# A change to a kernel

A Trainium2 kernel in raw Bass. Each change is traced through the code before it is run; then its result is given, and at the end why.

## The inputs

From the reference program:

~~~python
D_MODEL = 1024
BATCH = 1
SEQ = 256
DEPTH = 2
DEC_BATCH = 8
DEC_SEQ = 8
PAST_LEN = 2048
PAGE_SIZE = 128
GLA_HEADS = 4
GLA_DK = D_MODEL // 16
GLA_DV = D_MODEL // 8
GLA_LOWRANK = 16
GLA_TAU = 16.0
RET_HEADS = 4
RET_DK = D_MODEL // 16
RET_DV = D_MODEL // 8
ROPE_BASE = 10000.0
MIX_CHUNK = 32
XA_HEADS = 4
XA_DH = D_MODEL // 8
MEM_LEN = 256
D_FF = ((8 * D_MODEL // 3 + 255) // 256) * 256
CONV_W = 3
NORM_EPS = 1e-6
N_BRANCH = 3
SPLIT_SIZES = (GLA_HEADS * GLA_DK, GLA_HEADS * GLA_DK, GLA_HEADS * GLA_DV, GLA_HEADS * GLA_DV, GLA_LOWRANK,
               RET_HEADS * RET_DK, RET_HEADS * RET_DK, RET_HEADS * RET_DV, RET_HEADS * RET_DV,
               XA_HEADS * XA_DH, N_BRANCH * D_MODEL)
IN_COLS = sum(SPLIT_SIZES)
kernel_name = 'gla_retnet_memxattn_convffn_step'
~~~

The reference program's inputs, by name, type and shape:

~~~text
x_prompt: float32 [1, 256, 1024]
x_sample: float32 [8, 8, 1024]
mem_prompt: float32 [1, 256, 1024]
state_gla: float32 [2, 8, 4, 64, 128]
state_ret: float32 [2, 8, 4, 64, 128]
state_ffn_conv: float32 [2, 8, 2, 2816]
cache_mem_k: float32 [2, 8, 256, 4, 128]
cache_mem_v: float32 [2, 8, 256, 4, 128]
norm1_g: float32 [2, 1024]
w_in: float32 [2, 1024, 6672]
gla_a_up: float32 [2, 16, 256]
gla_a_b: float32 [2, 256]
gla_onorm_g: float32 [2, 512]
ret_gnorm_g: float32 [2, 512]
mem_norm_g: float32 [2, 1024]
w_mem_kv: float32 [2, 1024, 1024]
w_br_gla: float32 [2, 512, 1024]
w_br_ret: float32 [2, 512, 1024]
w_br_xa: float32 [2, 512, 1024]
b_gate: float32 [2, 3072]
w_out: float32 [2, 1024, 1024]
norm2_g: float32 [2, 1024]
w_up: float32 [2, 1024, 5632]
conv_w: float32 [2, 3, 2816]
conv_b: float32 [2, 2816]
w_down: float32 [2, 2816, 1024]
final_g: float32 [1024]
~~~

## The kernel

This version passes the check below. Parts that the changes do not touch are left out, as marked.

~~~python
import math
from contextlib import ExitStack
import concourse.bass as bass
import numpy as np
from concourse import mybir
D_MODEL, SEQ, DEPTH, DEC_BATCH, DEC_SEQ, PAST = 1024, 256, 2, 8, 8, 2048
HEADS, DK, DV, LOWRANK, CHUNK, MEM = 4, 64, 128, 16, 32, 256
D_FF, CONV_W, ROPE_BASE = 2816, 3, 10000.0
P = 128
KT_ = D_MODEL // P
NS = DEC_BATCH * DEC_SEQ
T = SEQ + NS
# ... lines 13 to 16 left out
UW = 8 * P
XSCALE = float(DV) ** -0.5
U_PAR, U_MK, U_MV, U_GA, U_XQ, U_QK, U_GV, U_RV, U_SIL, U_GATE = 0, 1, 5, 9, 10, 14, 22, 26, 30, 38
U_BR, U_OUT, U_UP1, U_DN1, U_UP2, U_DN2, UNITS = 62, 74, 82, 106, 118, 138, 148
C_N1, C_N2, C_MN, C_BG, C_CW, C_CB, C_AB, C_ON, C_GN, C_AU = 0, 8, 16, 24, 48, 114, 136, 138, 142, 146
C_CS = C_AU + 256
NPAR = C_CS + FT * 16
K_ID, K_ONE, K_CEN, K_PERM, K_MASK, K_COS, K_SIN = 0, 128, 256, 384, 512, 832, 1152
K_DQ, K_DK, K_RST, K_DE, K_BM, K_CM, NCON = 1472, 2112, 2752, 3072, 3076, 3084, 3088
def build_trunk(nc, w, x_in, mem_in, cache_k, cache_v, st_in, consts, final_g,
# ... lines 27 to 31 left out
    with ctx:
        def sb(name, shape, dt=f32):
            return ctx.enter_context(nc.sbuf_tensor(name, shape, dt))
        def sem(name):
            return ctx.enter_context(nc.semaphore(name))
        raw = sb("raw", [P, 4, UW])
        whi = sb("whi", [P, 4, UW], f32r)
        wlo = sb("wlo", [P, 2, UW], f32r)
        x = sb("x", [P, KT_, T])
        hh = sb("hh", [P, KT_, T], f32r)
        hl = sb("hl", [P, KT_, T], f32r)
        oh = sb("oh", [P, 12, T], f32r)
        ol = sb("ol", [P, 12, T], f32r)
        par = sb("par", [P, NPAR])
# ... lines 46 to 48 left out
        rmem_t = sb("rmem_t", [P, 16])
# ... lines 50 to 61 left out
        def at(o, *dims):
            n = math.prod(dims)
            v = arena[:, o:o + n]
            if len(dims) == 2:
                v = v.rearrange("p (a b) -> p a b", a=dims[0])
            if len(dims) == 3:
                v = v.rearrange("p (a b c) -> p a b c", a=dims[0], b=dims[1])
            return v
        o_qk = ar(8 * T)
# ... lines 71 to 73 left out
        memraw = at(o_v, KT_, MEM)
# ... lines 75 to 85 left out
        s0 = at(o_s + 1024, 2, 8, P)
# ... lines 87 to 93 left out
        sS = at(o_g + 9472, 512)
        zsb, tmpa, ln1 = at(o_sil, 2, T), at(o_sil + 2 * T, 2, T), at(o_sil + 4 * T, 2, T)
        bcum, eb = at(o_sil + 6 * T, 2, T), at(o_gn, 2, T)
        enb, ee = at(o_sil + 2 * T, 2, T), at(o_sil + 4 * T, 2, T)
        rt = at(o_gn + 2 * T, 2, T)
        osb, gsq, gri, of_ = at(o_gn, 2 * T), at(o_gn + 2 * T, 2 * T), at(o_ke, 2 * T), at(o_ke + 2 * T, 2 * T)
        PART = (slice(0, 2 * SEQ), slice(2 * SEQ, 2 * T))
        TOK = (slice(0, SEQ), slice(SEQ, T))
        def heads(v):
            return v.rearrange("p (e t) -> p e t", e=2)
        sq, hf = at(o_gn, 2, T), at(o_qk, 8, T)
        acc, mt = at(o_ke, 2, T), at(o_kt, 2, T)
        mf = at(o_qk, 8, T)
        AP_ = 258 + 80
        apad = [at(o_g + i * 340, 340) for i in range(2)]
        cc = [[at(o_g + 700 + (3 * i + k) * 340, 340) for k in range(3)] for i in range(2)]
        gg = [at(o_g + 2800 + i * 340, 340) for i in range(2)]
        ff, tb = at(o_g + 3500, 2, T), at(o_g + 3500 + 2 * T, 2, T)
        ident, ones, cent, perm = (con[:, k:k + P] for k in (K_ID, K_ONE, K_CEN, K_PERM))
        pb = [ctx.enter_context(nc.psum_tensor(f"bank{i}", [P, 512], f32)) for i in range(8)]
        A, C, B = pb[0:2], pb[2:4], pb[4:8]
        RB = [A[0], A[1], B[3]]
        loaded = [sem(f"unit_loaded{i}") for i in range(4)]
        hi_ready, lo_ready, unit_done = sem("hi_ready"), sem("lo_ready"), sem("unit_done")
        x_in_s, con_s, mem_s, fg_s = sem("x_loaded"), sem("consts_loaded"), sem("mem_loaded"), sem("final_g_loaded")
        cache_s = [sem(f"cache_loaded{i}") for i in range(4)]
        st_s = [sem(f"state_loaded{i}") for i in range(2)]
        out_s = {n: sem(f"stored_{n}") for n in ("mk", "mv", "pst", "sst0", "sst1", "conv", "y")}
        sq_ready, sq_used = sem("square_ready"), sem("square_summed")
        rs_ready, hf_ready, hh_ready, hl_ready = sem("rms_ready"), sem("normed_ready"), sem("normed_hi_ready"), sem("normed_lo_ready")
        mh_ready, ml_ready = sem("mem_hi_ready"), sem("mem_lo_ready")
        memk_ready, rmt_done, rmt_ready = sem("memk_ready"), sem("mem_rms_turned"), sem("mem_rms_by_row")
        evac = sem("scalar_evacuated")
        memv_ready = sem("memv_ready")
        xscore, xmax, xexp, xp_ready = sem("xscores_done"), sem("xmax_ready"), sem("xexp_ready"), sem("xprobs_ready")
        xpt, xpt_ready, xo_done, xoh, xol = sem("xprobs_turned"), sem("xprobsT_ready"), sem("xout_done"), sem("xout_hi"), sem("xout_lo")
        xk_used, xv_used, xst = sem("cache_k_used"), sem("cache_v_used"), sem("sample_scoresT_ready")
        z_done, ln_ready, b_ready, eb_ready = sem("z_done"), sem("ln_ready"), sem("cumsum_ready"), sem("decays_ready")
        rot_done, rot_used, ke_ready, qd_ready = sem("rot_done"), sem("rot_used"), sem("kend_ready"), sem("qdkd_ready")
        v_ready, kt_done, kt_ready, ktm_ready, ktc_ready = (sem(n) for n in ("v_ready", "kendT_done", "kendT_ready", "kendT_of_batches", "kendT_of_chunks"))
        up_done, sc_done, scm_ready, s_ready = sem("chunk_updates_done"), sem("scores_done"), sem("scores_masked"), sem("states_ready")
        o_done, us_done, snew = sem("o_done"), sem("sample_updates_done"), sem("sample_states_new")
        osb_ready, xc_done, gsq_ready, gss_done, gsr_ready = sem("o_copied"), sem("o_centred"), sem("o_squared"), sem("o_square_summed"), sem("o_rms_ready")
        of_ready, ohr, olr = sem("o_final"), sem("o_hi_ready"), sem("o_lo_ready")
        sig_ready, sil_ready = sem("sigmoid_ready"), sem("silu_ready")
        br_used, mg_ready, mgh, mgl = sem("branch_products_used"), sem("merged_ready"), sem("merged_hi"), sem("merged_lo")
        x_ready = sem("x_updated")
        ap_ready = sem("a_scaled")
# ... lines 142 to 147 stand in the diff
        ACT_PER, DVE_PER = PER["act"], PER["dve"]
        act_n, dve_n = [0], [0]
        block = ctx.enter_context(nc.Block())
        @block.sync
        def _(sp):
            sp.dma_start(con[:, 0:K_MASK], consts[:, 0:K_MASK]).then_inc(mat_s, 16)
            for j in range(2):
                sp.dma_start(memraw[:, 4 * j:4 * j + 4, :], mem_in[:, 4 * j:4 * j + 4, :]).then_inc(mem0_s[j], 16)
# ... lines 156 to 163 left out
            with sp.Fori(1, DEPTH * UNITS // 4) as i:
                for s in range(4):
                    src = w[sp.snap(i * 4 + s)]
                    sp.wait_ge(hi_ready, i * 4 + s - 3)
                    sp.wait_ge(lo_ready, i * 4 + s - 3)
                    sp.dma_start(raw[:, s, :], src).then_inc(loaded[s], 16)
        @block.gpsimd
        def _(pool):
            def lo(u, s, l, iv=0):
                pool.wait_ge(hi_ready, l * UNITS + iv + u + 1)
                pool.wait_ge(unit_done, l * UNITS + iv + u - 1)
                pool.tensor_tensor(out=wlo[:, s % 2, :], in0=raw[:, s, :], in1=whi[:, s, :].bitcast(f32),
                                   op=ALU.subtract).then_inc(lo_ready, 1)
# ... lines 177 to 182 stand in the diff
                lo(2, 2, l)
                lo(3, 3, l)
                with pool.Fori(1, UNITS // 4) as i:
                    for s in range(4):
                        lo(s, s, l, i * 4)
        @block.scalar
        def _(act):
            l = [0]
            def link(ins):
                act_n[0] += 1
                ins.then_inc(act_c, 1)
                return ins
            def wait_chain():
                act.wait_ge(act_c, l[0] * ACT_PER + act_n[0])
            def hi(u, iv=0):
                s = u % 4
                act.wait_ge(loaded[s], (l[0] * UNITS + iv + (u - s)) * 4 + 16)
                if not (isinstance(iv, int) and iv + u < 4):
                    act.wait_ge(unit_done, l[0] * UNITS + iv + u - 3)
                nc.scalar.activation(whi[:, s, :], raw[:, s, :], ACT.Copy).then_inc(hi_ready, 1)
            def done(u, iv=0):
                act.wait_ge(unit_done, l[0] * UNITS + iv + u + 1)
            def squares(j, base):
                act.wait_ge(sq_used, l[0] * 16 + base + j - 1)
                nc.scalar.activation(sq[:, j % 2, :], x[:, j, :], ACT.Square).then_inc(sq_ready, 1)
# ... lines 208 to 211 left out
            for j in range(KT_):
# ... lines 213 to 215 left out
                nc.scalar.activation(sq[:, j % 2, 0:MEM], memraw[:, j, :], ACT.Square).then_inc(sq_ready, 1)
            act.wait_ge(sq_used, 8)
            nc.scalar.activation(rs[:, 0:MEM], B[0][:, 0:MEM], ACT.Sqrt, bias=zp[:, 0:1], scale=1.0 / D_MODEL).then_inc(rs_ready, 1)
            act.wait_ge(x_in_s, 32)
            for j in range(4):
                act.wait_ge(sq_used, 8 + j - 1)
                nc.scalar.activation(sq[:, j % 2, :], x[:, j, :], ACT.Square).then_inc(sq_ready, 1)
            act.wait_ge(rs_ready, 1)
            act.wait_ge(prol, 3)
            act.wait_ge(rmt_done, 1)
            nc.scalar.activation(rmem_t[:, :], B[1][:, 0:16], ACT.Copy).then_inc(rmt_ready, 1)
            with act.Fori(0, DEPTH) as lv:
                l[0] = lv
                act.wait_ge(loaded[0], (lv * UNITS) * 4 + 16)
                nc.scalar.activation(par[:, :], raw[:, 0, 0:NPAR], ACT.Copy).then_inc(hi_ready, 1)
# ... lines 231 to 240 stand in the diff
                hi(3)
                for m in (6, 7):
                    act.wait_ge(x_ready, lv * 24 + 16 + m + 1)
                    squares(m, 8)
                hi(4)
                done(U_MK)
                hi(U_MK + 4)
# ... lines 248 to 252 left out
                act.dma_start(mk_out[lv], memK).then_inc(out_s["mk"], 16)
                act.wait_ge(rmt_ready, 1)
                for u in range(U_MV, U_GA):
                    done(u)
                    if u == U_GA - 1:
                        for mtile in range(2):
                            nc.scalar.activation(memV[:, mtile, :], B[mtile][:, :], ACT.Copy, scale=rmem_t[:, 8 * mtile:8 * mtile + 1]).then_inc(memv_ready, 1)
                    hi(u + 4)
                    for j in (2 * (u - U_MV), 2 * (u - U_MV) + 1):
                        act.wait_ge(hf_ready, lv * 8 + j + 1)
                        nc.scalar.activation(oh[:, j, :], hf[:, j, :], ACT.Copy).then_inc(hh_ready, 1)
                act.wait_ge(memv_ready, lv * 2 + 2)
                act.dma_start(mv_out[lv], memV).then_inc(out_s["mv"], 16)
                done(U_GA)
                nc.scalar.activation(tmpa[0:LOWRANK, 0, :], A[U_GA % 2][0:LOWRANK, 0:T], ACT.Copy).then_inc(evac, 1)
                hi(U_GA + 4)
                for h in range(4):
                    u = U_XQ + h
                    done(u)
                    nc.scalar.activation(xq[:, h, :], A[u % 2][:, 0:T], ACT.Copy).then_inc(evac, 1)
# ... lines 273 to 361 left out
                for u in (U_GV + 2, U_GV + 3):
                    done(u)
                    if u == U_RV - 1:
                        for a in range(3):
                            nc.scalar.activation(vt[:, 0, a, :], B[a][:, :], ACT.Copy).then_inc(v_ready, 1)
# ... lines 367 to 369 left out
                for u in range(U_RV, U_SIL):
                    done(u)
                    if u == U_SIL - 1:
                        for a in range(3):
                            nc.scalar.activation(vt[:, 1, a, :], RB[a][:, :], ACT.Copy).then_inc(v_ready, 1)
                    hi(u + 4)
                    for p in ((0, 1, 2), (3,), (), ())[u - U_RV]:
                        act.wait_ge(kt_done, lv * 4 + p + 1)
                        nc.scalar.activation(kT[:, p].rearrange("p a b -> p (a b)"), B[p % 3][:, 0:3 * P], ACT.Copy).then_inc(kt_ready, 1)
# ... lines 379 to 382 left out
                act.wait_ge(out_s["mk"], lv * 16 + 16)
                act.wait_ge(out_s["mv"], lv * 16 + 16)
                act.wait_ge(xol, lv * 5 + 5)
                for p in range(2):
                    act.dma_start(s0[:, p], st_in[lv, p]).then_inc(st_s[p], 16)
                def gated(u):
                    done(u)
                    if u < U_GATE:
                        i = u - U_SIL
                        nc.scalar.activation(sil[:, i, :], A[u % 2][:, 0:T], ACT.Sigmoid).then_inc(sig_ready, 1)
                    else:
                        j = u - U_GATE
                        nc.scalar.activation(G[:, j, :], A[u % 2][:, 0:T], ACT.Sigmoid,
                                             bias=par[:, C_BG + j:C_BG + j + 1]).then_inc(evac, 1)
                    hi(u + 4)
                for p in range(4):
                    u = U_SIL + 8 * p
                    gated(u)
                    gated(u + 1)
# ... lines 402 to 431 stand in the diff
                        act.dma_start(s0[:, p], st_in[lv, p + 2]).then_inc(st_s[p], 16)
                for mp in range(4):
                    for b in range(3):
                        hi_u = U_BR + 3 * mp + b
                        done(hi_u)
                        hi(hi_u + 4)
                    for mm in range(2):
                        m = 2 * mp + mm
                        act.wait_ge(mg_ready, lv * 8 + m + 1)
                        nc.scalar.activation(oh[:, m, :], mf[:, m, :], ACT.Copy).then_inc(mgh, 1)
                for m in range(KT_):
# ... lines 443 to 446 left out
                    nc.scalar.activation(hh[:, m, :], x[:, m, :], ACT.Copy, scale=par[:, C_N2 + m:C_N2 + m + 1]).then_inc(hh_ready, 1)
                    squares(m, 16)
                rms(B[3], lv * 16 + 24)
                def ups(u0, n, j0):
                    with act.Fori(0, n // 2) as i:
                        for s in range(2):
# ... lines 453 to 456 left out
                            nc.scalar.activation(sv[:, :, 0:2], par[:, bass.ds(k * 16 + C_CS, 16)].rearrange("p (b t) -> p b t", b=8),
                                                 ACT.Copy).then_inc(a_ready, 1)
# ... lines 459 to 468 left out
                            nc.scalar.activation(oh[:, i * 2 + s, :], ff[:, s, :], ACT.Copy).then_inc(fh_ready, 1)
                ups(U_UP1, FA, 0)
                for u in range(U_DN1, U_UP2):
                    done(u)
                    hi(u + 4)
                ups(U_UP2, FB, FA)
# ... lines 475 to 485 stand in the diff
                act.wait_ge(out_s["conv"], lv * 16 + 16)
                act.wait_ge(mem_s, lv * 16 + 16)
                act.wait_ge(out_s["sst0"], lv * 32 + 32)
                act.wait_ge(out_s["sst1"], lv * 32 + 32)
                assert act_n[0] == ACT_PER
            l[0] = DEPTH
            for m in range(4, KT_):
# ... lines 493 to 501 stand in the diff
            V = nc.vector
            def link(ins):
                dve_n[0] += 1
                ins.then_inc(dve_c, 1)
                dve.wait_ge(dve_c, l[0] * DVE_PER + dve_n[0])
            V.memset(zp[:, 0:1], EPS).then_inc(prol, 1)
            V.memset(zp[:, 1:2], GEPS).then_inc(prol, 1)
            dve.wait_ge(rs_ready, 1)
            V.reciprocal(rmem[:, :], rs[:, 0:MEM]).then_inc(prol, 1)
            dve.wait_ge(prol, 3)
            dve.wait_ge(mat_s, 16)
            dve.wait_ge(con_s, 16)
            dve.wait_ge(fg_s, 16)
            dve.wait_ge(x_in_s, 32)
            dve.sem_inc(x_ready, 24)
            for e in range(2):
                V.memset(qz[64 - 64 * e:128 - 64 * e, e, :], 0.0).then_inc(qz_zero, 1)
            dve.sem_inc(f_ready, 8)
# ... lines 520 to 522 left out
            def norm(gain, hv, xh, xl):
                for j in range(KT_ + 1):
                    if j < KT_:
                        V.scalar_tensor_tensor(out=hf[:, j, :], in0=x[:, j, :], scalar=gain[:, j:j + 1], in1=rs[:, :],
                                               op0=ALU.mult, op1=ALU.mult).then_inc(hf_ready, 1)
                    if j and xh is not None:
                        dve.wait_ge(hh_ready, hv + j)
                        V.tensor_tensor(out=xl[:, j - 1, :], in0=hf[:, j - 1, :], in1=xh[:, j - 1, :].bitcast(f32),
                                        op=ALU.subtract).then_inc(hl_ready, 1)
# ... lines 532 to 541 stand in the diff
                    dve.wait_ge(unit_done, lv * UNITS + U_MK + h + 1)
                    V.tensor_tensor(out=memK[:, h, :], in0=A[(U_MK + h) % 2][:, 0:MEM], in1=rmem[:, :], op=ALU.mult).then_inc(memk_ready, 1)
                norm(par[:, C_N1:C_N1 + 8], lv * 16, oh, ol)
                def xmaxes(e):
                    dve.wait_ge(xscore, lv * 5 + e + 1)
                    bank = B[e] if e < 4 else C[1]
                    link(V.tensor_reduce(out=sml[:, 4 * e:4 * e + 2], in_=bank[:, :].rearrange("p (a m) -> p a m", a=2),
                                         axis=AX.X, op=ALU.max))
                    V.tensor_scalar(sml[:, 4 * e + 2:4 * e + 4], sml[:, 4 * e:4 * e + 2], -XSCALE, None, ALU.mult).then_inc(xmax, 1)
# ... lines 551 to 559 left out
                def xlo(e):
# ... lines 561 to 565 left out
                    V.tensor_tensor(out=o, in0=i0, in1=i1.bitcast(f32), op=ALU.subtract).then_inc(xol, 1)
# ... lines 567 to 625 left out
                def silu(i):
                    dve.wait_ge(sig_ready, lv * 8 + i + 1)
                    V.scalar_tensor_tensor(out=sil[:, i, :], in0=sil[:, i, :], scalar=par[:, C_ON + i:C_ON + i + 1],
                                           in1=A[(U_SIL + i) % 2][:, 0:T], op0=ALU.mult, op1=ALU.mult).then_inc(sil_ready, 1)
                def pair_operands(p):
# ... lines 631 to 634 left out
                    for a in range(2):
                        V.tensor_tensor(out=kTc[:, 4 * a:4 * a + 4, :], in0=kT[:, p, a:a + 1, :].to_broadcast([P, 4, P]),
                                        in1=con[:, K_CM:K_CM + 4].rearrange("p (b o) -> p b o", o=1).to_broadcast([P, 4, P]),
                                        op=ALU.mult).then_inc(ktc_ready, 1)
                    V.tensor_tensor(out=kTm[64:128, :, :], in0=kT[64:128, p, 2:3, :].to_broadcast([64, 8, P]),
                                    in1=con[64:128, K_BM:K_BM + 8].rearrange("p (b o) -> p b o", o=1).to_broadcast([64, 8, P]),
                                    op=ALU.mult).then_inc(ktm_ready, 1)
# ... lines 642 to 645 left out
                for p in range(4):
# ... lines 647 to 649 left out
                    if p:
                        dve.wait_ge(out_s["pst"], lv * 64 + p * 16)
# ... lines 652 to 666 left out
                    dve.sem_inc(carrier, 1)
                    for e in range(2):
                        V.copy_predicated(scm[:, e * SEQ:(e + 1) * SEQ], mask[:, 0:SEQ], C[0][:, e * SEQ:(e + 1) * SEQ]).then_inc(scm_ready, 1)
                        V.copy_predicated(scm[:, 2 * SEQ + e * NS:2 * SEQ + (e + 1) * NS], mask[:, SEQ:T],
                                          C[1][:, e * NS:(e + 1) * NS]).then_inc(scm_ready, 1)
                    if p == 0:
# ... lines 673 to 691 stand in the diff
                        dve.wait_ge(gsr_ready, lv * 8 + 2 * p + j + 1)
                        link(V.reciprocal(gri[:, PART[j]], gri[:, PART[j]]))
                        if p == 0 and j == 0:
                            silu(6)
                        link(V.tensor_tensor(out=of_[:, PART[j]], in0=C[j][:, 0:2 * (SEQ, NS)[j]], in1=gri[:, PART[j]], op=ALU.mult))
                        V.tensor_tensor(out=heads(of_[:, PART[j]]), in0=heads(of_[:, PART[j]]), in1=sil[:, 2 * p:2 * p + 2, TOK[j]],
                                        op=ALU.mult).then_inc(of_ready, 1)
                    if p == 0:
                        silu(7)
                    for j in range(2):
                        dve.wait_ge(ohr, lv * 8 + 2 * p + j + 1)
                        V.tensor_tensor(out=hl[:, 2 * p:2 * p + 2, TOK[j]], in0=heads(of_[:, PART[j]]), in1=hh[:, 2 * p:2 * p + 2, TOK[j]].bitcast(f32),
                                        op=ALU.subtract).then_inc(olr, 1)
                dve.wait_ge(evac, lv * EVACS + 37)
                BR = [A, C, B]
                for mp in range(4):
                    for b in range(3):
                        dve.wait_ge(unit_done, lv * UNITS + U_BR + 3 * mp + b + 1)
                        for mm in range(2):
                            m = 2 * mp + mm
                            V.tensor_tensor(out=(acc if b == 0 else mt)[:, mm, :], in0=BR[b][mm][:, 0:T], in1=G[:, 8 * b + m, :],
                                            op=ALU.mult).then_inc(br_used, 1)
                        dve.wait_ge(br_used, lv * 24 + 6 * mp + 2 * b + 2)
# ... lines 715 to 717 left out
                        if b == 2:
# ... lines 719 to 721 left out
                            for mm in range(2):
                                m = 2 * mp + mm
                                dve.wait_ge(mgh, lv * 8 + m + 1)
                                V.tensor_tensor(out=ol[:, m, :], in0=mf[:, m, :], in1=oh[:, m, :].bitcast(f32),
                                                op=ALU.subtract).then_inc(mgl, 1)
                for m in range(KT_):
                    dve.wait_ge(unit_done, lv * UNITS + U_OUT + m + 1)
# ... lines 729 to 771 left out
                def downs(u_q0, u_q1, banks):
                    for q, u in ((0, u_q0), (1, u_q1)):
                        dve.wait_ge(unit_done, lv * UNITS + u)
# ... lines 775 to 788 left out
        def _(pe):
            l = [0]
            MM = nc.tensor.matmul
            def ready(u, iv=0):
                pe.wait_ge(hi_ready, l[0] * UNITS + iv + u + 1)
                pe.wait_ge(lo_ready, l[0] * UNITS + iv + u + 1)
            def three(out, s, c, n, xh, xl, first, last, flip=False):
                wh, wl = whi[:, s % 4, c:c + n], wlo[:, s % 2, c:c + n]
                prods = ((wh, xh), (wh, xl), (wl, xh))
                for i, (a, b) in enumerate(prods):
                    if flip:
                        a, b = b, a
                    r = MM(out, a, b, start=first and i == 0, stop=last and i == 2, skip_group_check=True)
                return r
            def wait_bank(u):
                if U_MK + 2 <= u < U_MV:
                    pe.wait_ge(memk_ready, l[0] * 4 + u - 2)
                elif u == U_GA:
                    pe.wait_ge(memk_ready, l[0] * 4 + 4)
# ... lines 808 to 814 stand in the diff
                    pe.wait_ge(evac, l[0] * EVACS + 13 + u - U_GATE - 1)
                elif U_OUT <= u < U_OUT + 2:
                    pe.wait_ge(br_used, l[0] * 24 + 24)
                elif U_OUT + 2 <= u < U_UP1:
                    pe.wait_ge(x_ready, l[0] * 24 + 24 + u - U_OUT - 1)
            def unit(u, xh, xl, n, first_wait=None, small=None):
                wait_bank(u)
                ready(u)
                for k in range(KT_):
                    if first_wait is not None:
                        pe.wait_ge(first_wait[0], first_wait[1] + k + 1)
                    wh, wl, o = whi[:, u % 4, k * P:(k + 1) * P], wlo[:, u % 2, k * P:(k + 1) * P], A[u % 2][:, 0:n]
                    for i, (a, b) in enumerate(((wh, xh), (wh, xl), (wl, xh))):
                        r = MM(o, a, b[:, k, 0:n], start=k == 0 and i == 0, stop=k == KT_ - 1 and i == 2, skip_group_check=True)
                        if small is not None and k * 3 + i < 23:
                            small(k * 3 + i)
                r.then_inc(unit_done, 1)
            def vunit(u, i, xh, xl, toks, banks, small=None):
                ready(u)
                for kk in range(2):
                    k = 2 * i + kk
                    wh, wl = whi[:, u % 4, kk * 512:(kk + 1) * 512], wlo[:, u % 2, kk * 512:(kk + 1) * 512]
                    for a, t0 in enumerate(toks):
                        for j, (x_, w_) in enumerate(((xh, wh), (xl, wh), (xh, wl))):
                            r = MM(banks[a][:, :], x_[:, k, t0:t0 + P], w_, start=k == 0 and j == 0, stop=k == KT_ - 1 and j == 2,
                                   skip_group_check=True)
                            n = kk * 3 * len(toks) + 3 * a + j
                            if small is not None and n < 17:
                                small(n)
                r.then_inc(unit_done, 1)
# ... lines 845 to 850 stand in the diff
            for j in range(4):
                sumsq(j, 8 + j + 1, C[1])
            pe.wait_ge(prol, 3)
            for a in range(2):
                r = MM(B[1][:, 8 * a:8 * a + 8], rmem[:, a * P:(a + 1) * P], ident[:, 0:8], start=True, stop=True, skip_group_check=True)
            r.then_inc(rmt_done, 1)
            with pe.Fori(0, DEPTH) as lv:
# ... lines 858 to 865 stand in the diff
                for i in range(4):
                    vunit(U_MV + i, i, hh, hl, (0, P), B)
                unit(U_GA, oh, ol, T, (hl_ready, lv * 16))
                for h in range(4):
                    unit(U_XQ + h, oh, ol, T)
                pe.wait_ge(memv_ready, lv * 2 + 2)
                pe.wait_ge(evac, lv * EVACS + 5)
                for e in range(4):
                    for a in range(2):
                        r = MM(B[e][:, a * MEM:(a + 1) * MEM], xq[:, e, a * P:(a + 1) * P], memK[:, e, :], start=True, stop=True,
                               skip_group_check=True)
# ... lines 877 to 941 left out
                pe.wait_ge(xol, lv * 5 + 3)
# ... lines 943 to 955 left out
                pe.wait_ge(evac, lv * EVACS + 13)
                pe.wait_ge(xol, lv * 5 + 4)
# ... lines 958 to 962 left out
                for i in range(4):
                    vunit(U_RV + i, i, oh, ol, toks, RB, lambda n: sample_values(2 * i, n))
                    if i == 0:
                        pe.wait_ge(v_ready, lv * 6 + 3)
                        for p in range(3):
                            turn_keys(p)
# ... lines 969 to 975 stand in the diff
                    if i >= 2 * NCH:
                        return
                    c, e = i // 2, i % 2
                    h = 2 * (p % 2) + e
                    r = MM(B[c // 4][64 * e:64 * e + 64, (c % 4) * P:(c % 4) * P + P], kTc[:, c, 64 * e:64 * e + 64],
                           vt[:, p // 2, c // 4, h * P:(h + 1) * P], start=True, stop=True, skip_group_check=True)
                    if i == 2 * NCH - 1:
                        r.then_inc(up_done, 1)
                def sample_update(p, i):
                    if i >= 2 * DEC_BATCH:
                        return
                    b, e = i // 2, i % 2
                    h = 2 * (p % 2) + e
                    r = MM(B[2 + b // 4][64 * e:64 * e + 64, (b % 4) * P:(b % 4) * P + P], kTm[64:128, b, 64 * e:64 * e + 64],
                           vt[64:128, p // 2, 2, h * P:(h + 1) * P], start=True, stop=True, skip_group_check=True, tile_position=(64, 64 * e))
                    if i == 2 * DEC_BATCH - 1:
                        r.then_inc(us_done, 1)
                def output(p, i):
                    if i < 6:
                        e, a = i % 2, i // 2
                        h = 2 * (p % 2) + e
                        if a < 2:
                            o, t0 = C[0][:, e * SEQ + a * P:e * SEQ + (a + 1) * P], e * SEQ + a * P
                            MM(o, vt[:, p // 2, a, h * P:(h + 1) * P], scm[:, t0:t0 + P], start=i == 0, stop=False, skip_group_check=True)
                        else:
                            t0 = 2 * SEQ + e * NS
                            MM(C[1][:, e * NS:(e + 1) * NS], vt[:, p // 2, 2, h * P:(h + 1) * P], scm[:, t0:t0 + NS], start=e == 0, stop=False,
                               skip_group_check=True)
                    elif i < 6 + NCH - 1:
                        c = i - 5
                        MM(heads(C[0][:, :])[:, :, c * CHUNK:(c + 1) * CHUNK], S[:, c - 1, :], qz[:, :, c * CHUNK:(c + 1) * CHUNK],
                           start=False, stop=c == NCH - 1, skip_group_check=True)
                    elif i < 6 + NCH - 1 + DEC_BATCH:
                        b = i - 6 - NCH + 1
                        r = MM(heads(C[1][:, 0:2 * NS])[:, :, 8 * b:8 * b + 8], s0[:, p % 2, b, :], qz[:, :, SEQ + 8 * b:SEQ + 8 * b + 8],
                               start=False, stop=b == 7, skip_group_check=True)
# ... lines 1012 to 1018 stand in the diff
                    pe.wait_ge(ktc_ready, lv * 8 + 2 * p + 2)
                    gated(u, lambda i: chunk_update(p, i))
# ... lines 1021 to 1056 stand in the diff
                        for mm in range(2):
                            for k in range(4):
                                xh, xl = (oh[:, 8 + k, :], ol[:, 8 + k, :]) if b == 2 else (hh[:, 4 * b + k, :], hl[:, 4 * b + k, :])
                                r = three(BR[b][mm][:, 0:T], u, (mm * 4 + k) * P, P, xh, xl, k == 0, k == 3)
                        r.then_inc(unit_done, 1)
                for m in range(KT_):
                    unit(U_OUT + m, oh, ol, T, (mgl, lv * 8) if m == 0 else None)
                    if m:
                        sumsq(m - 1, lv * 16 + 16 + m, B[3])
                def up_unit(u, i, bank, first=False):
# ... lines 1067 to 1073 left out
                    r.then_inc(unit_done, 1)
# ... lines 1075 to 1078 left out
                def ups(u0, n, j0, banks, peel):
# ... lines 1080 to 1083 left out
                    pe.sem_inc(carrier, 1)
# ... lines 1085 to 1087 left out
                def downs(u0, n, j0, banks, sums):
                    u = u0
                    for q in range(2):
                        for i in range(n // 2):
# ... lines 1092 to 1099 left out
                            r.then_inc(unit_done, 1)
                            u += 1
                            if sums and q == 1 and i < 4:
                                if i == 0:
                                    pe.wait_ge(x_ready, lv * 24 + 24 + 20)
                                sumsq(i, lv * 16 + 24 + i + 1, C[1])
                AC = [A[0], A[1], C[0], C[1]]
                ups(U_UP1, FA, 0, AC, True)
                downs(U_DN1, FA, 0, [B, AC], False)
                pe.wait_ge(x_ready, lv * 24 + 24 + 12)
# ... lines 1110 to 1119 stand in the diff
    c[:, K_ID:K_ID + P] = np.eye(P)
    c[:, K_ONE:K_ONE + P] = 1.0
    c[:, K_CEN:K_CEN + P] = np.eye(P) - 1.0 / P
    for m in range(P):
        if m % DK < DK // 2:
# ... lines 1125 to 1152 left out
def stream(i, a):
# ... lines 1154 to 1156 left out
    at = np.cumsum([0] + sizes)
    col = {n: w_in[:, at[j]:at[j + 1]] for j, n in enumerate(names)}
    par = np.zeros((P, UW), np.float32)
# ... lines 1160 to 1182 left out
def kernel(**inputs):
# ... lines 1184 to 1207 left out
    sst = r["sst_out"].reshape(DEPTH, 2, 2, P, DEC_BATCH, DV).transpose(1, 0, 4, 2, 3, 5).reshape(2, DEPTH, DEC_BATCH, HEADS, DK, DV)
# ... lines 1209 to 1215 left out
~~~

## The check

Each version is built for the chip and then run in the instruction-level simulator with its race detector on. The run must end, and the outputs must be finite and agree with the reference within bounds. A version can fail by a data race, a semaphore race, a deadlock, NaN or inf, wrong values, a read of memory that it has not written, or a refusal by the build. The simulator fills memory that was never written with NaN and refuses most reads of bytes that still belong to an earlier tile.

## Change 1, to the kernel above

~~~diff
--- before.py
+++ after.py
@@ -142,6 +142,7 @@
         a_ready, c_ready, g_ready, f_ready, fh_ready, fl_ready = (sem(n) for n in ("conv_state_in_place", "conv_ready", "gelu_ready", "ff_ready", "ff_hi", "ff_lo"))
         act_c, dve_c = sem("scalar_chain"), sem("vector_chain")
         prol = sem("prologue_done")
+        last_done = sem("layer_units_done")
         mat_s, mem0_s = sem("matrices_loaded"), [sem(f"first_memory_loaded{i}") for i in range(2)]
         qz_ready, qz_zero = sem("padded_queries_ready"), sem("queries_padded_with_zeros")
         carrier = sem("wait_carrier")
@@ -177,6 +178,11 @@
             with pool.Fori(0, DEPTH) as l:
                 pool.wait_ge(hi_ready, l * UNITS + 1)
                 pool.sem_inc(lo_ready, 1)
+                for j in range(KT_):
+                    pool.wait_ge(mh_ready, l * 8 + j + 1)
+                    pool.scalar_tensor_tensor(out=hl[:, j, 0:MEM], in0=memraw[:, j, :], scalar=par[:, C_MN + j:C_MN + j + 1],
+                                              in1=hh[:, j, 0:MEM].bitcast(f32), op0=ALU.mult, op1=ALU.subtract).then_inc(ml_ready, 1)
+                pool.wait_ge(last_done, l + 1)
                 pool.wait_ge(hi_ready, l * UNITS + 2)
                 pool.tensor_tensor(out=wlo[:, 1, :], in0=raw[:, 1, :], in1=whi[:, 1, :].bitcast(f32),
                                    op=ALU.subtract).then_inc(lo_ready, 1)
@@ -231,10 +237,11 @@
                 for b in range(4):
                     act.dma_start(cache[:, b, :], cache_k[lv, b]).then_inc(cache_s[b], 16)
                 hi(1)
-                hi(2)
                 act.wait_ge(hi_ready, lv * UNITS + 1)
                 for j in range(KT_):
                     nc.scalar.activation(hh[:, j, 0:MEM], memraw[:, j, :], ACT.Copy, scale=par[:, C_MN + j:C_MN + j + 1]).then_inc(mh_ready, 1)
+                act.wait_ge(last_done, lv + 1)
+                hi(2)
                 for m in (4, 5):
                     act.wait_ge(x_ready, lv * 24 + 16 + m + 1)
                     squares(m, 8)
@@ -402,30 +409,30 @@
                     act.wait_ge(s_ready, lv * 4 + p + 1)
                     act.dma_start(pst_out[lv, p], S[:, NCH - 1, :]).then_inc(out_s["pst"], 16)
                     gated(u + 2)
+                    gated(u + 3)
+                    act.wait_ge(o_done, lv * 4 + p + 1)
+                    for j in range(2):
+                        if p < 2:
+                            nc.scalar.activation(gsq[:, PART[j]], C[j][:, 0:2 * (SEQ, NS)[j]], ACT.Square).then_inc(gsq_ready, 1)
+                        else:
+                            nc.scalar.activation(osb[:, PART[j]], C[j][:, 0:2 * (SEQ, NS)[j]], ACT.Copy).then_inc(osb_ready, 1)
+                    gated(u + 4)
                     if p >= 2:
-                        act.wait_ge(o_done, lv * 4 + p + 1)
+                        act.wait_ge(xc_done, lv * 2 + p - 1)
                         for j in range(2):
-                            nc.scalar.activation(osb[:, PART[j]], C[j][:, 0:2 * (SEQ, NS)[j]], ACT.Copy).then_inc(osb_ready, 1)
-                    gated(u + 3)
-                    if p < 2:
-                        act.wait_ge(o_done, lv * 4 + p + 1)
-                    else:
-                        act.wait_ge(xc_done, lv * 2 + p - 1)
-                    for j in range(2):
-                        nc.scalar.activation(gsq[:, PART[j]], C[j][:, 0:2 * (SEQ, NS)[j]], ACT.Square).then_inc(gsq_ready, 1)
-                    gated(u + 4)
-                    act.wait_ge(snew, lv * 4 + p + 1)
-                    act.dma_start(sst_out[lv, p], s0[:, p % 2]).then_inc(out_s[f"sst{p % 2}"], 16)
+                            nc.scalar.activation(gsq[:, PART[j]], C[j][:, 0:2 * (SEQ, NS)[j]], ACT.Square).then_inc(gsq_ready, 1)
+                    gated(u + 5)
                     act.wait_ge(gss_done, lv * 4 + p + 1)
                     for j in range(2):
                         nc.scalar.activation(gri[:, PART[j]], B[2 + j][:, 0:2 * (SEQ, NS)[j]], ACT.Sqrt, scale=1.0 / DV,
                                              bias=zp[:, 0:1] if p < 2 else zp[:, 1:2]).then_inc(gsr_ready, 1)
-                    gated(u + 5)
+                    act.wait_ge(snew, lv * 4 + p + 1)
+                    act.dma_start(sst_out[lv, p], s0[:, p % 2]).then_inc(out_s[f"sst{p % 2}"], 16)
                     gated(u + 6)
+                    gated(u + 7)
                     for j in range(2):
                         act.wait_ge(of_ready, lv * 8 + 2 * p + j + 1)
                         nc.scalar.activation(hh[:, 2 * p:2 * p + 2, TOK[j]], heads(of_[:, PART[j]]), ACT.Copy).then_inc(ohr, 1)
-                    gated(u + 7)
                     act.wait_ge(out_s["pst"], lv * 64 + p * 16 + 16)
                     if p < 2:
                         act.wait_ge(out_s[f"sst{p}"], lv * 32 + 16)
@@ -475,11 +482,11 @@
                 act.wait_ge(fh_ready, lv * FT + FT)
                 act.dma_start(conv_out[lv], cout[:, :, :]).then_inc(out_s["conv"], 16)
                 act.dma_start(memraw, mem_in).then_inc(mem_s, 16)
-                for u in range(U_DN2, UNITS):
+                for u in range(U_DN2, UNITS - 2):
                     done(u)
                     if u + 4 < UNITS:
                         hi(u + 4)
-                    if U_DN2 + 4 <= u < UNITS - 2:
+                    if U_DN2 + 4 <= u:
                         m = u - U_DN2 - 4
                         act.wait_ge(x_ready, lv * 24 + 24 + 16 + m + 1)
                         squares(m, 24)
@@ -493,9 +500,10 @@
                 act.wait_ge(x_ready, DEPTH * 24 + 16 + m + 1)
                 squares(m, 8)
             rms(C[1], DEPTH * 16 + 16)
-            act.wait_ge(hf_ready, DEPTH * 8 + 8)
-            act.dma_start(y_out, hf).then_inc(out_s["y"], 16)
-            act.wait_ge(out_s["y"], 16)
+            for lo_, hi_ in ((0, 5), (5, KT_)):
+                act.wait_ge(hf_ready, DEPTH * 8 + hi_)
+                act.dma_start(y_out[:, lo_:hi_, :], hf[:, lo_:hi_, :]).then_inc(out_s["y"], 16)
+            act.wait_ge(out_s["y"], 32)
         @block.vector
         def _(dve):
             l = [0]
@@ -532,10 +540,6 @@
             with dve.Fori(0, DEPTH) as lv:
                 l[0] = lv
                 dve.wait_ge(hi_ready, lv * UNITS + 1)
-                for j in range(KT_):
-                    dve.wait_ge(mh_ready, lv * 8 + j + 1)
-                    V.scalar_tensor_tensor(out=hl[:, j, 0:MEM], in0=memraw[:, j, :], scalar=par[:, C_MN + j:C_MN + j + 1],
-                                           in1=hh[:, j, 0:MEM].bitcast(f32), op0=ALU.mult, op1=ALU.subtract).then_inc(ml_ready, 1)
                 for h in range(4):
                     if h == 3:
                         inverse_rms(lv * 2 + 2)
@@ -673,19 +677,19 @@
                         for i in range(1, 4):
                             silu(i)
                     dve.wait_ge(us_done, lv * 4 + p + 1)
+                    dve.wait_ge(o_done, lv * 4 + p + 1)
                     for b in range(DEC_BATCH):
                         upd = B[2 + b // 4][:, (b % 4) * P:(b % 4) * P + P]
                         dec = zdec[:, p, b:b + 1] if p < 2 else con[:, K_DE + 2 * (p - 2) + 1:K_DE + 2 * (p - 2) + 2]
                         i = V.scalar_tensor_tensor(out=s0[:, p % 2, b, :], in0=s0[:, p % 2, b, :], scalar=dec, in1=upd, op0=ALU.mult, op1=ALU.add)
-                        if b < 7:
-                            link(i)
-                        else:
+                        if b == DEC_BATCH - 1:
                             i.then_inc(snew, 1)
                     if p == 0:
                         silu(4)
-                        silu(5)
                     if p < 3:
                         pair_operands(p + 1)
+                    if p == 0:
+                        silu(5)
                     if p:
                         dve.wait_ge(olr, lv * 8 + 2 * p)
                     for j in range(2):
@@ -808,7 +812,7 @@
                 elif U_XQ < u < U_GV:
                     pe.wait_ge(evac, l[0] * EVACS + u - U_GA - 1)
                 elif U_SIL <= u < U_SIL + 2:
-                    pe.wait_ge(evac, l[0] * EVACS + 13)
+                    pe.wait_ge(v_ready, l[0] * 6 + 4 + u - U_SIL)
                 elif U_SIL + 2 <= u < U_GATE + 2:
                     pe.wait_ge(sil_ready, l[0] * 8 + u - U_SIL - 1)
                 elif U_GATE + 2 <= u < U_BR:
@@ -845,6 +849,7 @@
             def sumsq(j, n, bank, width=T):
                 pe.wait_ge(sq_ready, n)
                 MM(bank[:, 0:width], ones, sq[:, j % 2, 0:width], start=j == 0, stop=j == KT_ - 1).then_inc(sq_used, 1)
+            pe.sem_inc(last_done, 1)
             pe.wait_ge(mat_s, 16)
             for j in range(KT_):
                 sumsq(j, j + 1, B[0], MEM)
@@ -858,8 +863,20 @@
                 l[0] = lv
                 pe.wait_ge(hi_ready, lv * UNITS + 1)
                 pe.sem_inc(unit_done, 1)
+                pe.wait_ge(hi_ready, lv * UNITS + U_MK + 1)
+                for k in range(KT_):
+                    pe.wait_ge(ml_ready, lv * 8 + k + 1)
+                    for xm in (hh, hl):
+                        MM(A[U_MK % 2][:, 0:MEM], whi[:, U_MK, k * P:(k + 1) * P], xm[:, k, 0:MEM], start=k == 0 and xm is hh, stop=False,
+                           skip_group_check=True)
+                pe.wait_ge(lo_ready, lv * UNITS + U_MK + 1)
+                for k in range(KT_):
+                    r = MM(A[U_MK % 2][:, 0:MEM], wlo[:, U_MK, k * P:(k + 1) * P], hh[:, k, 0:MEM], start=False, stop=k == KT_ - 1,
+                           skip_group_check=True)
+                r.then_inc(unit_done, 1)
                 for h in range(4):
-                    unit(U_MK + h, hh, hl, MEM, (ml_ready, lv * 8) if h == 0 else None)
+                    if h:
+                        unit(U_MK + h, hh, hl, MEM)
                     if h < 2:
                         sumsq(4 + 2 * h, lv * 16 + 13 + 2 * h, C[1])
                         sumsq(5 + 2 * h, lv * 16 + 14 + 2 * h, C[1])
@@ -969,7 +986,6 @@
                     if i == 1:
                         pe.wait_ge(kt_ready, lv * 4 + 1)
                         turn_keys(3)
-                pe.wait_ge(v_ready, lv * 6 + 6)
                 def gated(u, small=None):
                     unit(u, oh, ol, T, small=small)
                 def chunk_update(p, i):
@@ -1012,7 +1028,6 @@
                         if b == 7:
                             r.then_inc(o_done, 1)
                 pe.wait_ge(qz_zero, 2)
-                pe.wait_ge(xol, lv * 5 + 5)
                 for p in range(4):
                     u = U_SIL + 8 * p
                     pe.wait_ge(kt_ready, lv * 4 + 4)
@@ -1021,36 +1036,40 @@
                     pe.wait_ge(qz_ready, lv * 8 + 2 * p + 2)
                     if p:
                         pe.wait_ge(of_ready, lv * 8 + 2 * p)
+                    else:
+                        pe.wait_ge(xol, lv * 5 + 5)
                     for a in range(2):
                         MM(heads(C[0][:, :])[:, :, a * P:(a + 1) * P], kd[:, p, a * P:(a + 1) * P], qz[:, :, a * P:(a + 1) * P],
                            start=True, stop=True, skip_group_check=True)
                     MM(heads(C[1][:, 0:2 * NS]), kd[:, p, T - P:T], qz[:, :, SEQ:T], start=True, stop=True,
                        skip_group_check=True).then_inc(sc_done, 1)
                     gated(u + 1)
+                    pe.wait_ge(ktm_ready, lv * 4 + p + 1)
+                    pe.wait_ge(v_ready, lv * 6 + 6)
+                    gated(u + 2, lambda i: sample_update(p, i))
                     pe.wait_ge(s_ready, lv * 4 + p + 1)
                     pe.wait_ge(st_s[p % 2], lv * 32 + 16 * (1 + p // 2))
                     pe.wait_ge(scm_ready, lv * 16 + 4 * p + 4)
-                    gated(u + 2, lambda i: output(p, i))
-                    pe.wait_ge(ktm_ready, lv * 4 + p + 1)
-                    gated(u + 3, lambda i: sample_update(p, i))
+                    gated(u + 3, lambda i: output(p, i))
+                    gated(u + 4)
                     if p >= 2:
                         pe.wait_ge(osb_ready, lv * 4 + 2 * (p - 2) + 2)
                         MM(C[0][:, :], cent, osb[:, PART[0]], start=True, stop=True)
                         MM(C[1][:, 0:2 * NS], cent, osb[:, PART[1]], start=True, stop=True).then_inc(xc_done, 1)
-                    gated(u + 4)
+                    gated(u + 5)
                     pe.wait_ge(snew, lv * 4 + p + 1)
                     pe.wait_ge(gsq_ready, lv * 8 + 2 * p + 2)
                     MM(B[2][:, :], ones, gsq[:, PART[0]], start=True, stop=True)
                     MM(B[3][:, 0:2 * NS], ones, gsq[:, PART[1]], start=True, stop=True).then_inc(gss_done, 1)
-                    gated(u + 5)
                     gated(u + 6)
                     gated(u + 7)
                 BR = [A, C, B]
                 pe.wait_ge(evac, lv * EVACS + 37)
-                pe.wait_ge(olr, lv * 8 + 8)
                 for mp in range(4):
                     for b in range(3):
                         u = U_BR + 3 * mp + b
+                        if mp == 0 and b < 2:
+                            pe.wait_ge(olr, lv * 8 + 4 * b + 4)
                         if mp:
                             pe.wait_ge(br_used, lv * 24 + 6 * (mp - 1) + 2 * b + 2)
                         ready(u)
@@ -1110,10 +1129,12 @@
                 ups(U_UP2, FB, FA, B, False)
                 pe.wait_ge(x_ready, lv * 24 + 24 + 16)
                 downs(U_DN2, FB, FA, [AC, B], True)
+                pe.wait_ge(unit_done, (lv + 1) * UNITS)
+                pe.sem_inc(last_done, 1)
             for m in range(4, KT_):
                 sumsq(m, DEPTH * 16 + 8 + m + 1, C[1])
 EVACS = 37
-PER = {"act": 6, "dve": 234}
+PER = {"act": 6, "dve": 206}
 def constants():
     c = np.zeros((P, NCON), np.float64)
     r = np.arange(P)
~~~

### Trace

1. The diff, in order.
- `last_done`: new semaphore.
- Pool: eight `hl` memory residuals (`ml_ready`), then a `last_done` wait ahead of unit 1's `wlo` slot 1.
- Scalar: `hi(2)` moves behind the memory copies and `last_done`.
- Scalar gated loop: squares, copies, Sqrt and the `sst` store change places.
- Scalar layer end: `done(146)` and `done(147)` vanish.
- `y` store: split 0:5 and 5:8, final wait 32.
- Vector: memory residuals removed; `o_done` wait added; seven links per pair removed; `silu(5)` moves; PER 234 to 206.
- PE: `U_SIL` waits `v_ready`; initial `last_done`; unit 1 split in two passes; `v_ready` 6, `xol` 5 and `olr` waits moved; sample updates swap with outputs; layer-end `last_done`.

2. `last_done` counts. The PE increments once before layer 0, so `lv + 1` = 1 passes. Layer 0 ends with `pe.wait_ge(unit_done, (lv + 1) * UNITS)` = 148 and an increment to 2, which layer 1 awaits. The final value 3 has no reader. Only the PE increments it.

3. Are `whi` slots overwritten early in layer 1? `hi(1)` has `iv` = 0 and u < 4, so it makes no `unit_done` wait. The last scalar `done(u)` is u = 145, value 146. Unit 145 is slot 1's last user, so slot 1 is free. Slots 2 and 3 belong to units 146 and 147; `hi(2)` and `hi(3)` follow `last_done`, which covers both.

4. `wlo` slot 1 was last read by unit 147, and Pool's unit-1 write follows `last_done`. `lo(2)` waits `unit_done` 148+1, which the PE's next-layer increment gives. Raw slot 0 for `par` holds unit 148 and needs hi and lo counts of 145, both met without the PE's end.

5. `par`, `hh` and `hl` can now be rewritten while units 146 and 147 run. Gains and conv constants were last needed before the ff tiles; the scalar queue waited all `fh_ready`, and unit 142 already consumed every lo tile of the first down half. Down units read ff tiles from `oh`/`ol`, while `hh` serves the up units, which finished. The early cache load targets a location left out of the listing; nothing is concluded about it.

6. Pool operands: `memraw`, `hh`, `par` and `hl` are all SBUF, so the PSUM ban is not touched. `hi_ready` orders `par` and `mh_ready` orders `hh` after its write. The scalar queue received `memraw` before making `hh`, so that order carries over. The eight outputs are disjoint and none of the eight instructions reads what another of them writes, so the Trainium skill's warning about Q7 cores not synchronising between Pool instructions does not bite. It does not say whether Pool has this fused form; no printed line refuses it.

7. Removing the vector residuals removes an implicit order: `ml_ready` used to prove that vector had finished layer 0's x updates. Does unit 1's write to A[1] now race their PSUM reads? The second down group uses `[AC, B]`; its first half holds A[1]. Before `sumsq(0)` the PE waits `x_ready, lv * 24 + 24 + 20`, after all four first-half updates. A[1] and A[0] are free. The B banks are next written in the MV units, after `sumsq(4..7)`, whose squares each waited `x_ready` for m = 4 to 7. That closes B as well.

8. Unit 1 arithmetic: hi×hh and hi×hl for eight k, then lo×hh for eight k. `start` is true only on k = 0 with hh, `stop` only on the last. No other group enters A[1] meanwhile. These are the same 24 products and one `unit_done`. `ml_ready` 8 and `lo_ready` +2 are both reachable: scalar makes `mh` before waiting `last_done`.

9. Scalar layer end: u = 142..145 give squares 0..3. The PE's sums follow units 143..146, so `sumsq(3)` needs squares after `done(145)`, with no cycle. Squares 4 and 5 stand behind `last_done`, but the PE's layer end needs only squares 0..3.

10. `U_SIL` banks: units 30 and 31 use A[0] and A[1]. `RB` is copied as `v_ready` 4, 5, 6 from A[0], A[1], B[3]. Waits of 4 and 5 match. The first B[3] write is now the sample update, after `v_ready` 6. B[0..2] are freed by `kt_ready` 4. Chunk updates for p = 0 read `vt[:,0]`, covered by `v_ready` 3 earlier.

11. `xol` 5 now precedes the p = 0 scores into C. Before it only `gated(30)` runs, using A[0], B[0], B[1]. Turned keys had already used B[0] and B[1], RV had used A[0], and `ktc_ready` comes from vector. `xlo`'s exact place is left out.

12. Sample before output: `sample_update(p)` writes B[2], B[3] in u+2. Their earlier use is the previous pair's Sqrt read; `of_ready` 2p, waited before the scores, follows `gsr_ready`. The sample update has 16 pieces and the output 21, both below 23. Vector then updates `s0` in place while output reads it in u+3: `dve.wait_ge(o_done, ...)` stands in front. Output itself follows `st_s`, so the load is ordered too. `pair_operands(p+1)` rewriting `qz`, `kTm` is behind both counts.

13. Links: 7 × 4 = 28, and 234 − 28 = 206. The eight instructions touch disjoint `s0[:, p % 2, b, :]`. Only b = 7 carries `snew`. The DMA needs b = 0..6 landed as well: the Trainium skill gives the Vector queue as strict FIFO and says the next op does not start until the pipe empties, while allowing an unheld op to start earlier. It warns about same-engine reads after writes, which do not occur here. Completion of the last of eight equal-size streams carries the others; this is a residual risk.

14. Deadlock for p = 0. `silu(1..3)` needs units 31..33. Unit 33 needs `sil_ready` 2, from `silu(1)`, and `scm_ready` 4, done earlier. Then `us_done`, `o_done`, `snew`. Unit 34 needs 3, unit 35 needs 4, both given. `silu(4)` needs unit 34 and frees unit 36; `silu(5)` needs unit 35 and frees unit 37. `silu(6)` follows `gsr_ready`, which scalar gives after unit 35 and the sums. Scalar reaches `gated(36)` after `snew`; unit 38 awaits `sil_ready` 7, and `silu(6)` needs only unit 36. For p = 2: osb after u+3, centring after u+4, squares, then u+5 and the sums. It advances.

15. C banks in p = 2: osb reads before `xc_done`, squares after it, vector after `gsr_ready`. No two engines meet in one bank.

16. `olr`: two per pair. b = 0 reads rows 0..3, two pairs, count 4; b = 1 reads rows 4..7, count 8, also after vector's last C read. b = 0 writes A, freed by `evac` 37. b = 2 comes later, so B is free.

17. `y`: `hf_ready` 16+5 and 16+8 cover rows 0..4 and 5..7. Two DMAs share one semaphore, but only the full 32 is awaited.

18. Weighing: the riskiest new access is unit 1's A[1] write without vector's residuals in between; `x_ready` +20 closes it. Next is the single `snew`, supported by queue order. Hidden cache placement and Pool's fused form leave some doubt. No printed fault remains, so the forecast is a pass.

Verdict before the run: it passes the check (chance of passing: 77 in 100).

### Result

The version was refused by the build.

~~~text
ValueError: I-130: Engine Pool is invalid for TensorScalarPtr instruction. Must be DVE. A scalar_tensor_tensor runs only on the Vector engine (DVE), and the compiler refuses the program. Use nc.vector.scalar_tensor_tensor
  line 1225, in kernel: build_trunk(nc, *args)
  line 171, in build_trunk: @block.gpsimd
  line 183, in _: pool.scalar_tensor_tensor(out=hl[:, j, 0:MEM], in0=memraw[:, j, :], scalar=par[:, C_MN + j:C_MN + j + 1],
~~~

## Trying a fix

The build refuses line 183: a `TensorScalarPtr` on Pool, which `scalar_tensor_tensor` becomes and only DVE runs. Change 1 moved the memory residual `memraw * gain - hh` from Vector to Pool in that fused form; step 6 left its legality open. No other Pool call shown uses it. A repair that keeps the loop on Pool can form the same two roundings with instructions Pool takes. Pool already issues `tensor_tensor`, so a multiply by the broadcast gain and a subtract do. The product needs fp32 room: `memraw[:, j, :]` serves, since `mh_ready` shows its scalar reader finished and `mem_s` reloads it for the next layer. The subtract reads what the multiply wrote, so it waits on a semaphore. Moving the loop back to Vector would also build, but would undo that part of the change.

~~~diff
--- before.py
+++ after.py
@@ -144,4 +144,5 @@
         prol = sem("prologue_done")
         last_done = sem("layer_units_done")
+        mgain_ready = sem("memory_gain_applied")
         mat_s, mem0_s = sem("matrices_loaded"), [sem(f"first_memory_loaded{i}") for i in range(2)]
         qz_ready, qz_zero = sem("padded_queries_ready"), sem("queries_padded_with_zeros")
@@ -181,6 +182,10 @@
                 for j in range(KT_):
                     pool.wait_ge(mh_ready, l * 8 + j + 1)
-                    pool.scalar_tensor_tensor(out=hl[:, j, 0:MEM], in0=memraw[:, j, :], scalar=par[:, C_MN + j:C_MN + j + 1],
-                                              in1=hh[:, j, 0:MEM].bitcast(f32), op0=ALU.mult, op1=ALU.subtract).then_inc(ml_ready, 1)
+                    pool.tensor_tensor(out=memraw[:, j, :], in0=memraw[:, j, :],
+                                       in1=par[:, C_MN + j:C_MN + j + 1].to_broadcast([P, MEM]),
+                                       op=ALU.mult).then_inc(mgain_ready, 1)
+                    pool.wait_ge(mgain_ready, l * 8 + j + 1)
+                    pool.tensor_tensor(out=hl[:, j, 0:MEM], in0=memraw[:, j, :], in1=hh[:, j, 0:MEM].bitcast(f32),
+                                       op=ALU.subtract).then_inc(ml_ready, 1)
                 pool.wait_ge(last_done, l + 1)
                 pool.wait_ge(hi_ready, l * UNITS + 2)
~~~

Both Pool instructions are now `tensor_tensor`, the form of the accepted weight residuals. `mgain_ready` gains eight per layer, matching `l * 8 + j + 1`, and `ml_ready` keeps its count. The in-place product follows the scalar read and precedes every reuse of `memraw` through `ml_ready` and the PE. The two-dimensional broadcast is a small risk. The larger one is a fault the refusal hid, such as the seven unlinked state updates or an early load into a left-out location. Chance of passing: 66 in 100.

The patched version failed with a semaphore race.

~~~text
SemaphoreRace: Pool (I-124) increments semaphore 105:lo_ready from 148 to 149 and is not ordered after SP (I-7370)'s wait for it >= 147, which can be met by Pool (I-217) (incremented it to 147) and also by this update: on hardware the wait may pass after either.
~~~

### A second try, on top of the first

The first fault is gone: the program builds, and a race the refusal hid now shows. SP's wait for `lo_ready` >= 147 guards the raw slot of unit 146, whose Pool subtraction I-217 gives 147. I-124, the layer's `pool.sem_inc(lo_ready, 1)`, gives 149 and does not wait for earlier Pool subtractions to complete. It waits only for `hi_ready` 149, the `par` copy. That copy used to follow `done(146)` and `done(147)`, hence both subtractions; change 1 ends the loop at `UNITS - 2`. The increment can now stand in for a missing one, and SP may overwrite raw data still being read. A repair must put it after the counted increments: a Pool wait for `lo_ready` 148. Restoring the scalar waits would undo the overlap. The PE's `unit_done` increment already has such a wait.

~~~diff
--- before.py
+++ after.py
@@ -179,4 +179,5 @@
             with pool.Fori(0, DEPTH) as l:
                 pool.wait_ge(hi_ready, l * UNITS + 1)
+                pool.wait_ge(lo_ready, l * UNITS)
                 pool.sem_inc(lo_ready, 1)
                 for j in range(KT_):
~~~

The wait asks for 0 in layer 0 and 148 in layer 1, exactly the Pool increments made before it, so the bare increment follows all that SP's waits for 146 to 148 count. Those subtractions depend only on earlier units, so no cycle arises. The chance is held down by faults still hidden behind this one: the seven unlinked state updates, the early writes at the layer boundary and loads into left-out locations. Chance of passing: 66 in 100.

The patched version passed the check.

The second run passes the check, so it accepts both patches together. The patched version was not run on a chip.

The last patch cures the fault. It gives up one overlap: Pool's memory products of layer 1 now start behind the completion of `lo` for unit 147. The rest of change 1 stays. Restoring `done(146)` and `done(147)` would be another place.

"Those subtractions depend only on earlier units" is false: `lo` also waits for its own unit's `hi_ready`. "A repair must put it after the counted increments" is too strict: an increment ordered after SP's wait would be safe too. The first try's in-place product in `memraw` rests partly on left-out lines, since the other users of those bytes are not all printed; the passing run supports it.

## Why change 1 failed

The engine alone decides the refusal; shapes, memory spaces and waits play no part. The rule comes from the build's message. Before the change the same call, with the same operands, stood in the vector block as `V.scalar_tensor_tensor`.

The semaphore race has its own rule. An increment that a `>=` wait did not count is safe if it is ordered after the wait, or after all the increments that the wait counted. After change 1 the `hi_ready` wait in front of `pool.sem_inc(lo_ready, 1)` gives neither order. Before the change the scalar queue's last `done` calls gave the second order: the PE finishes a unit only after waiting for that unit's `lo_ready`. Nothing in Pool's own code gave it, so shortening a scalar loop took it away.

On a chip. The build refuses this version, so no program exists and nothing reaches a chip.

The trace in hindsight. Step 6 left the deciding question open. It reached the very instruction and wrote: "no printed line refuses it". It had checked operand memory and core order, and nothing after it settled the question, so silence was treated as permission.

The printed code gave the warning. The compute instruction that Pool is shown to use before the change is `pool.tensor_tensor`, while each printed `scalar_tensor_tensor` stood in the vector block. That question was to be ranked first; step 18 left it as "some doubt" beside a forecast of 77 percent, and its "No printed fault remains" was false.

The second fault was missed as well. Step 1 listed that `done(146)` and `done(147)` vanish. Steps 3 and 4 then asked which slots are free, but not which bare increments had relied on those waits. Step 4 noted that the raw slot for `par` is free without the PE's end; the next question was whether `pool.sem_inc(lo_ready, 1)` could now come before the last subtractions complete. Step 2 listed the increments of `last_done` and the wait in front of the layer-end one, and it holds; `lo_ready` needed the same.

To carry over. When a change moves an instruction to another engine, check that this exact instruction form, here `scalar_tensor_tensor` with a pointer scalar on Pool, is accepted there before tracing its waits. A kernel that uses only `tensor_tensor` on that engine gives no support for the fused form. When a change removes a wait, look for each increment, bare `sem_inc` calls first, that the removed wait had kept behind another queue's wait for the same semaphore or behind the increments which that wait counts.
